# A change to a kernel

A Trainium2 kernel in raw Bass. Each change is traced through the code before it is run; then its result is given, and at the end why.

## The inputs

From the reference program:

~~~python
D_MODEL = 1024
BATCH = 1
SEQ = 1024
DEPTH = 1
N_MIXERS = 2
EPS = 1e-6
GDN_QK_HEADS = 8
GDN_V_HEADS = 16
GDN_HEAD_DIM = 128
GDN_CONV = 4
GDN_CHUNK = 64
GDN_QK_W = GDN_QK_HEADS * GDN_HEAD_DIM
GDN_V_W = GDN_V_HEADS * GDN_HEAD_DIM
GDN_CONV_W = 2 * GDN_QK_W + GDN_V_W
GDN_IN = GDN_CONV_W + GDN_V_W + 2 * GDN_V_HEADS
NSA_HEADS = 16
NSA_GROUPS = 4
NSA_HPG = NSA_HEADS // NSA_GROUPS
NSA_HEAD_DIM = 64
NSA_CMP_LEN = 32
NSA_CMP_STRIDE = 16
NSA_SLC_LEN = 64
NSA_TOP_K = 8
NSA_WINDOW = 512
NSA_QBLOCK = 128
NSA_Q_W = NSA_HEADS * NSA_HEAD_DIM
NSA_KV_W = NSA_GROUPS * NSA_HEAD_DIM
NSA_IN = 2 * NSA_Q_W + 6 * NSA_KV_W + 3 * NSA_HEADS
REL_BUCKETS = 32
REL_MAX_DIST = 128
NEG_INF = -1e30
N_HEADS_A = 4
HEAD_DIM_A = 64
W_A = N_HEADS_A * 2 * HEAD_DIM_A
N_HEADS_B = 4
HEAD_DIM_B = D_MODEL // 8
W_B = N_HEADS_B * HEAD_DIM_B
CONV_W = 4
Q_BLOCK = 128
MLSTM_CHUNK = 64
N_IN = 4 * W_A + 5 * W_B + 2 * N_HEADS_B + 2 * D_MODEL
_drawn_inputs = setup_inputs
def setup_inputs(seed=0):
    out = dict(first_inputs(seed))
    for name, value in second_inputs(seed + 1).items():
        if name != "x":
            out[name + "_2"] = value
    return out
def setup_inputs(seed=0):
    import zlib
    import numpy as np
    out = dict(_drawn_inputs(seed))
    spreads = {}
    factors = {'ada_b': 3.06}
    for name, (base, spread) in spreads.items():
        noise = np.random.default_rng([zlib.crc32(name.encode()), seed]).standard_normal(out[name].shape)
        drawn = base * np.exp(spread * noise) if base else spread * noise
        out[name] = jnp.asarray(drawn.astype(out[name].dtype))
    for name, factor in factors.items():
        out[name] = (out[name] * factor).astype(out[name].dtype)
    return out
~~~

## The kernel

This version passes the check below. Parts that the changes do not touch are left out, as marked.

~~~python
from contextlib import ExitStack
import numpy as np
import concourse.bass as bass
from concourse import mybir
F32 = mybir.dt.float32
F32R = mybir.dt.float32r
ALU = mybir.AluOpType
ACT = mybir.ActivationFunctionType
AX = mybir.AxisListType.X
P = 128
D = 1024
T = 1024
KD = D // P
# ... lines 14 to 16 left out
QK_HEADS = 8
V_HEADS = 16
DH = 128
# ... lines 20 to 24 left out
HB = 4
TAPS = 4
NEG = -1.0e30
EXP_LN = "natural_log_exp_and_others"
def bc(ap, axis, n):
    ap = ap.unsqueeze(axis)
    shape = list(ap.shape)
    shape[axis] = n
    return ap.broadcast_to(shape)
def stage_norm(nc, ctx, io, keep):
    own = ExitStack()
    with own:
# ... lines 37 to 40 left out
        sem = nc.alloc_semaphore
# ... lines 42 to 99 left out
        def scalar(act):
            act.wait_ge(small_in, 48)
            nc.scalar.activation(cond[:], c_col[:], ACT.Silu).then_inc(cond_done, 1)
# ... lines 103 to 115 left out
            for k in range(KD):
# ... lines 117 to 123 left out
                nc.scalar.activation(h_hi[:, k, :], h[:, k % 3, :], ACT.Copy).then_inc(hi_done, 1)
# ... lines 125 to 149 left out
        def vector(dve, split):
# ... lines 151 to 184 left out
            modulate(slice(0, FIRST), ps_first, 0)
# ... lines 186 to 188 left out
            modulate(slice(FIRST, KD), ps_mod, 1)
# ... lines 190 to 195 left out
            for k in range(KD - GATE_LATE, KD):
                add_up(ada_g, gate_in, acc_g, gacc_done, k)
        def vector_gate(dve):
            dve.wait_ge(mod_ready, 3)
            nc.vector.tensor_tensor(keep["gate"][:], ps_gate[:, 0:KD], ada_b[:, 2 * KD:3 * KD], ALU.add
# ... lines 201 to 212 stand in the diff
        j, h = s[1:3]
# ... lines 214 to 226 stand in the diff
                behind.append((total, ("nsum",) + w))
                behind.append((scale, ("norm",) + w))
    def send(n):
        nonlocal sent, behind
        for _ in range(min(n, len(slices) - sent)):
            s = slices[sent]
            if s[2:] == (0, 1):
                out.append(("split", s[1]))
            elif s[2:] == (0, 2):
                out.append(("weights", s[1]))
            out.append(s)
            sent += 1
            behind = [(n - 1, x) for n, x in behind]
            out.extend(x for n, x in sorted(behind, key=lambda e: e[0]) if n <= 0)
            behind = [(n, x) for n, x in behind if n > 0]
            if s[3] == KD - 1:
                finish(s)
    g = i - 1
    if i == 0:
        send(2 * 2 * KD)
        out.extend([("gcols",), ("bcast", 0)])
        send(14)
        out.append(("edge", 0))
        for b in range(4):
            for what in ("decay", "dexp"):
                out.append((what, 0, b))
                send(2)
        send(len(slices))
        return out + [x for n, x in sorted(behind, key=lambda e: e[0])]
    if i == 1:
        out.append(("reset", 0))
        send(2)
        out.append(("queries", 0))
        for b in range(4):
            out.extend([("gram", 0, b), ("grammul", 0, b)])
            send(2)
        for b in range(4):
            out.extend([("vcols", 0, b), ("kcols", 0, b), ("vmul", 0, b), ("kmul", 0, b)])
            send(1)
    ahead = i < QK_HEADS
    out.append(("lanes_in",))
    send(AHEAD - sent)
    for q in range(LANE_STEPS):
        out.append(("lane", q))
        send(5)
# ... lines 272 to 278 stand in the diff
        out.append(("merge", q))
        send(4)
    if ahead:
        out.append(("dexp", i, 0))
    for c in range(NT):
# ... lines 284 to 300 left out
    send(len(slices))
    return out + [x for n, x in sorted(behind, key=lambda e: e[0])]
def stage_deltanet(nc, ctx, io, keep, norm):
    own = ExitStack()
    with own:
# ... lines 306 to 309 left out
        sem = nc.alloc_semaphore
        h_hi, h_lo, ident, ones = keep["h_hi"], keep["h_lo"], keep["ident"], keep["ones"]
        w_raw, w_hi, w_lo, tri, conv_w, adt = (keep[n] for n in ("w_raw", "w_hi", "w_lo", "tri", "conv_w", "adt"))
        pre = sb("pre", [P, 2, TAPS - 1 + T])
# ... lines 314 to 334 left out
        eg = sb("eg", [P, NT, V_HEADS])
        nbe = sb("nbe", [P, NT, V_HEADS])
# ... lines 337 to 339 left out
        p_job = [ps("p_job0"), ps("p_job1")]
        p_mone, p_mtwo, p_turn, p_pre = ps("p_mone"), ps("p_mtwo"), ps("p_turn"), ps("p_pre")
        p_head = [ps("p_head0"), ps("p_head1")]
        p_query = [p_mone, p_mtwo]
        grow = vb[:].rearrange("p a b c -> p (a b c)")[:, 0:T]
# ... lines 345 to 351 stand in the diff
        half_done = sem("b_half"); evac_done = sem("b_evac"); conv_step = sem("b_conv")
        pad_set = sem("b_pad"); silu_done = sem("b_silu")
        nsq_done = sem("b_nsq"); nss_done = sem("b_nss"); nln = sem("b_nln"); nexp = sem("b_nexp"); nmul = sem("b_nmul")
        z_stored = sem("b_zst")
        g_act = sem("b_gact"); g_dve = sem("b_gdve"); g_pe = sem("b_gpe"); g_out = sem("b_gout")
        rows_in = sem("b_rows")
        diff_done = sem("b_diff"); mask_done = sem("b_mask"); decay_done = sem("b_decay"); dbeta_done = sem("b_dbeta")
        edge_dve = sem("b_edged"); edge_act = sem("b_edgea"); gl_done = sem("b_gl"); qexp = sem("b_qexp"); qd_done = sem("b_qd")
        gram_ready = sem("b_gram"); gram_used = sem("b_gramu")
        v_ready = sem("b_vr"); vb_done = sem("b_vb"); k_ready = sem("b_kr"); kd_done = sem("b_kd")
        relayed = sem("b_relay"); al_in = sem("b_alin"); eye_in = sem("b_eyein"); lane_done = sem("b_lane")
        turned = sem("b_turned"); ul_out = sem("b_ulout"); diag_in = sem("b_diag"); u_zero = sem("b_uzero")
# ... lines 364 to 366 left out
        o_stored = [sem("b_os0"), sem("b_os1")]
        N_LANE = 2 * (BLK - 1)
        N_DIAG = 16 * (2 * NB - 1)
        N_ACT, N_DVE = 5, 4
        Uu = U[:].rearrange("p c a t -> p (c a) t")
# ... lines 372 to 378 stand in the diff
            return (NT * i + c) % SLOTS
        def gams(i, b):
            return gam[:, slot(i, 2 * b):slot(i, 2 * b) + 2]
        def job_bank(J, h):
# ... lines 383 to 390 stand in the diff
            return bank[lo:hi, 0:(n1 - n0) * w].rearrange("p (u t) -> p u t", t=w)
        with nc.Block() as block:
            @block.sync
            def _(sp):
                def load(J):
# ... lines 396 to 406 left out
                for i in range(N_IT):
                    g = i - 1
                    for s in plans[i]:
                        if s[0] == "weights" and 2 < job(i, s[1]) + 2 < N_JOBS:
                            load(job(i, s[1]) + 2)
                        elif s[0] == "bcast":
                            if i == 0:
                                sp.wait_ge(g_dve, 11)
                                sp.wait_ge(g_act, 5)
                                sp.dma_start(io["grows"][0:V_HEADS, :], grow[0:V_HEADS, :]).then_inc(g_out, 16)
                                sp.dma_start(io["grows"][V_HEADS:2 * V_HEADS, :], grow[32:48, :]).then_inc(g_out, 16)
# ... lines 418 to 423 left out
                            for kind in range(2):
                                for a in range(2):
                                    r = kind * V_HEADS + 2 * i + a
                                    sp.dma_start(rows[:, kind, a, :], io["grows"][r:r + 1, :].broadcast_to([P, T])
                                                 ).then_inc(rows_in, 16)
                        elif s[0] == "grammul":
# ... lines 430 to 433 left out
                            for n in range(NB):
                                first = n * 2 * NT + 4 * b
                                sp.dma_start(io["a_lanes"][first:first + 4].rearrange("u s t -> s u t"),
# ... lines 437 to 458 left out
                                sp.dma_start(TD[blk(n), :, cut], io["t_lanes"][n * 2 * NT:(n + 1) * 2 * NT].rearrange(
                                    "u t s -> t u s")).then_inc(diag_in, 16)
                            for n in range(NB):
                                sp.dma_start(Uu[blk(n), :, blk(n)], io["u_lanes"][n * 2 * NT:(n + 1) * 2 * NT].rearrange(
                                    "u s t -> s u t")).then_inc(diag_in, 16)
# ... lines 464 to 470 stand in the diff
                            sp.dma_start(io["o_scr"][2 * g:2 * g + 2, :, c * P:(c + 1) * P].rearrange("a p t -> p a t"),
                                         oT[:, c % 2]).then_inc(o_stored[c % 2], 16)
                sp.wait_ge(z_stored, 16 * V_HEADS)
                for q in range(2):
                    sp.wait_ge(o_stored[q], 16 * QK_HEADS * NT // 2)
            @block.gpsimd
            def _(pool):
                pool.wait_ge(norm["gate_set"], 7)
                nc.gpsimd.memset(U[:], 0.0).then_inc(u_zero, 1)
                nc.gpsimd.memset(TD[:], 0.0).then_inc(u_zero, 1)
                pool.wait_ge(cst, 48)
                for i in range(N_IT):
# ... lines 483 to 508 left out
            def _(act):
                def evac(J, h, func=ACT.Copy):
                    act.wait_ge(half_done, 2 * J + h + 1)
                    nc.scalar.activation(pre[:, J % 2, TAPS - 1 + h * HALF:TAPS - 1 + (h + 1) * HALF], job_bank(J, h)[:],
                                         func).then_inc(evac_done, 1)
                norm["scalar"](act)
                def first_tap(i, j):
                    nc.scalar.activation(conv_dst(i, j), pre[:, job(i, j) % 2, 0:T], ACT.Copy,
# ... lines 517 to 521 left out
                evac(0, 0)
                evac(0, 1)
                act.wait_ge(evac_done, 2)
                nc.scalar.activation(gt0[0:48, :], pre[0:48, 0, TAPS - 1:], ACT.Identity, scale=adt[0:48, 2:3],
                                     bias=adt[0:48, 1:2]).then_inc(g_act, 1)
                evac(1, 0)
                evac(1, 1)
                act.wait_ge(evac_done, 4)
# ... lines 530 to 536 left out
                for i in range(N_IT):
                    g = i - 1
                    for s in plans[i]:
                        if s[0] == "evac":
                            j, h = s[1:]
                            J = job(i, j)
                            if J == 1:
                                continue
                            if h == 0:
                                if J == 2:
# ... lines 547 to 557 stand in the diff
                                                 ).then_inc(g_act, 1)
                            act.wait_ge(g_act, 6)
                            nc.scalar.activation(eg[:], cols[:, :, 32:48], ACT.Exp).then_inc(g_act, 1)
                        elif s[0] == "tap" and s[2] == 0 and i + s[1]:
                            j = s[1]
                            act.wait_ge(evac_done, 2 * job(i, j) + 2)
# ... lines 564 to 572 left out
                        elif s[0] == "silu":
                            j = s[1]
                            act.wait_ge(conv_step, 16 * i + 4 * (j + 1))
                            nc.scalar.activation(conv_dst(i, j), conv_dst(i, j), ACT.Silu).then_inc(silu_done, 1)
# ... lines 577 to 619 left out
                        elif s[0] == "merge":
                            q = s[1]
                            act.wait_ge(merge_ready, 4 * g + q + 1)
                            if q == 0:
                                act.wait_ge(nmul, 4 * min(i + 1, QK_HEADS))
                                nc.scalar.activation(PM[32:64, :, 0:BLK], grid(p_mone, 32, 64, BLK, 0, 16),
                                                     ACT.Copy).then_inc(merge_act, 1)
                            elif q == 1:
                                nc.scalar.activation(TD[32:64, :, 0:BLK], grid(p_turn, 32, 64, BLK, 0, 16),
                                                     ACT.Copy, scale=-1.0).then_inc(merge_act, 1)
                                nc.scalar.activation(Uu[0:32, :, 32:64], grid(p_turn, 0, 32, BLK, 0, 16),
                                                     ACT.Copy, scale=-1.0).then_inc(merge_act, 1)
                            elif q == 2:
                                nc.scalar.activation(PM[64:128, 0:8, :], grid(p_mone, 64, 128, 2 * BLK, 0, 8),
                                                     ACT.Copy).then_inc(merge_act, 1)
                            else:
                                nc.scalar.activation(Uu[0:64, 0:8, 64:128], grid(p_turn, 0, 64, 2 * BLK, 0, 8),
                                                     ACT.Copy, scale=-1.0).then_inc(merge_act, 1)
                        elif s[0] == "solve":
# ... lines 639 to 641 left out
                            for a in range(2):
                                act.wait_ge(solve_ready, 2 * m + a + 1)
                                nc.scalar.activation(vn[:, a, :], p_head[a][:, P:2 * P], ACT.Copy).then_inc(vn_done, 1)
                        elif s[0] == "write":
# ... lines 646 to 650 left out
                            nc.scalar.activation(oT[:, c % 2].rearrange("p a c -> p (a c)"), p_query[c % 2][:, 0:256],
                                                 ACT.Copy).then_inc(o_done, 1)
            @block.tensor
            def _(pe):
                def piece(J, h, k):
                    if h == 0 and k == 0:
                        pe.wait_ge(w_lo_done, J + 1)
                    if k == 0 and J >= 2:
# ... lines 659 to 666 stand in the diff
                    last = nc.tensor.matmul(bank, lo, h_hi[:, k, cut], start=False, stop=(k == KD - 1))
                    if k == KD - 1:
                        last.then_inc(half_done, 1)
                def first_pieces(k):
                    for J in range(2):
# ... lines 672 to 674 left out
                for i in range(N_IT):
                    g = i - 1
                    for s in plans[i]:
                        if s[0] == "slice":
                            if job(i, s[1]) > 1:
                                piece(job(i, s[1]), s[2], s[3])
# ... lines 681 to 697 left out
                        elif s[0] == "gram":
# ... lines 699 to 702 left out
                            for t in range(2):
                                c = slice((2 * b + t) * P, (2 * b + t + 1) * P)
# ... lines 705 to 722 left out
                                        qv[:, 1 + a, (2 * b + t) * P:(2 * b + t + 1) * P], ident[:])
                            last.then_inc(v_ready, 1)
                        elif s[0] == "kcols":
                            p, b = s[1:]
                            pe.wait_ge(nmul, 4 * (p + 1))
# ... lines 728 to 734 stand in the diff
                            last.then_inc(k_ready, 1)
                        elif s[0] == "merge":
                            q = s[1]
                            pe.wait_ge(merge_act, N_ACT * g + (0, 1, 2, 4)[q])
                            pe.wait_ge(merge_dve, N_DVE * g + q)
                            if q == 0:
# ... lines 741 to 744 left out
                                else:
                                    pe.wait_ge(kd_done, 4)
# ... lines 747 to 786 left out
                        elif s[0] == "write":
# ... lines 788 to 790 left out
                            pe.wait_ge(kd_done, 4 * (g + 1))
# ... lines 792 to 802 left out
            def _(dve):
# ... lines 804 to 812 left out
                for q in range(2):
                    nc.vector.memset(pre[:, q, 0:TAPS - 1], 0.0).then_inc(pad_set, 1)
# ... lines 815 to 821 left out
                def tap(i, j, q):
                    dst = conv_dst(i, j)
                    dve.wait_ge(conv_step, 16 * i + 4 * j + q)
                    nc.vector.scalar_tensor_tensor(dst, pre[:, job(i, j) % 2, q:q + T], conv_w[:, i, j, q:q + 1], dst,
# ... lines 826 to 830 left out
                for q in range(1, TAPS):
# ... lines 832 to 840 left out
                for t in range(NT):
                    c = slice(t * P, (t + 1) * P)
                    nc.vector.tensor_tensor_scan(grow[32:48, c], ones[32:48, :], gt1[32:48, c], 0.0,
                                                 ALU.mult, ALU.add).then_inc(g_dve, 1)
                for i in range(N_IT):
                    g = i - 1
                    for s in plans[i]:
                        if s[0] == "split" and 2 < job(i, s[1]) + 1 < N_JOBS:
                            split(job(i, s[1]) + 1)
# ... lines 850 to 875 left out
                        elif s[0] == "edge":
                            p = s[1]
                            dve.wait_ge(rows_in, 64 * (p + 1))
                            if p >= 1:
                                dve.wait_ge(kd_done, 4 * p)
# ... lines 881 to 911 left out
                        elif s[0] == "kmul":
# ... lines 913 to 917 left out
                            nc.vector.tensor_tensor(
                                kd[:, 2 * b:2 * b + 2],
                                bc(k_bank(p)[:, 0:256].rearrange("p (t c) -> p t c", t=2), 2, 2),
                                bc(edl[:, 2 * b:2 * b + 2, :], 3, P), ALU.mult).then_inc(kd_done, 1)
# ... lines 922 to 940 left out
                        elif s[0] == "merge":
                            q = s[1]
                            dve.wait_ge(merge_ready, 4 * g + q + 1)
                            if q == 0:
                                dve.wait_ge(nmul, 4 * min(i + 1, QK_HEADS))
# ... lines 946 to 986 left out
def stage_out(nc, io, keep, own):
    if True:
        def sb(name, shape, dt=F32):
            return own.enter_context(nc.sbuf_tensor(name, shape, dt))
        sem = nc.alloc_semaphore
        h_hi, h_lo, ones, eps, ident = (keep[n] for n in ("h_hi", "h_lo", "ones", "eps", "ident"))
        y2_hi = sb("y2_hi", [P, V_HEADS - KD - 2, T], F32R)
        y2_lo = sb("y2_lo", [P, V_HEADS - KD - 2, T], F32R)
# ... lines 995 to 1028 left out
        steps = [(q, n) for q in range(len(CH_PASS)) for n in range(V_HEADS)]
        first_ch = [sum(CH_PASS[:q]) for q in range(len(CH_PASS))]
        def sync(sp, next_load):
# ... lines 1032 to 1040 left out
            for m in range(len(steps)):
                if m < V_HEADS:
# ... lines 1043 to 1045 left out
                    sp.dma_start(zb[:, m % 3, :], io["z_scr"][m]).then_inc(oz_in[m % 3], 16)
# ... lines 1047 to 1060 left out
        def scalar(act):
            def squares(k):
                act.wait_ge(both_set, 5)
                act.wait_ge(bank_used, 2 * (k + 1))
                for r in range(2):
                    if 2 <= k < KD - 1:
                        act.wait_ge(added, 2 * (k - 2) + r + 1)
                    elif k < 2:
                        act.wait_ge(ylo_done, V_HEADS)
                        act.wait_ge(ss_done, V_HEADS)
# ... lines 1071 to 1084 left out
            for n in range(V_HEADS):
# ... lines 1086 to 1093 left out
                if n + 1 < V_HEADS:
                    square(n + 1)
                act.wait_ge(y_done, n + 1)
                nc.scalar.activation(y(0, n), zb[:, n % 3, :], ACT.Copy).then_inc(yhi_done, 1)
# ... lines 1098 to 1105 left out
            for k in range(KD):
                act.wait_ge(hh, k + 1)
                nc.scalar.activation(h_hi[:, k, :], hn[k % 3], ACT.Copy).then_inc(hhi, 1)
                if k == 1:
                    act.wait_ge(y_done, V_HEADS)
# ... lines 1111 to 1118 left out
            for i in range(2):
                nc.scalar.activation(keep["rin_col"][:, 4 * i:4 * i + 4], p_ss[i][:, 0::P], ACT.Copy
# ... lines 1121 to 1123 left out
        def tensor(pe, next_pieces):
# ... lines 1125 to 1134 left out
            def final_sums(r, part):
                bank = (p_s2, p_ss)[r]
                src = (total, sq, zb)[part]
                if part == 0:
                    pe.wait_ge(added, 2 * (KD - 3) - 1 + r)
                    pe.wait_ge(ln_done, 2 * V_HEADS)
# ... lines 1141 to 1148 left out
            for m, (q, n) in enumerate(steps):
                if q == 2 and n == V_HEADS - 1:
# ... lines 1151 to 1154 left out
                for c in range(CH_PASS[q]):
                    if q == 0 and c == 2 and n + 2 < V_HEADS:
                        sums(n + 2)
                    hi, lo = w_hi[:, m % 2, c * P:(c + 1) * P], w_lo[:, m % 2, c * P:(c + 1) * P]
                    for i in range(2):
# ... lines 1160 to 1162 left out
                        cut = slice(i * HALF, (i + 1) * HALF)
                        nc.tensor.matmul(bank[:], hi, y(0, n)[:, cut], start=(n == 0), stop=False)
                        nc.tensor.matmul(bank[:], hi, y(1, n)[:, cut], start=False, stop=False)
                        last = nc.tensor.matmul(bank[:], lo, y(0, n)[:, cut], start=False,
                                                stop=(n == V_HEADS - 1))
# ... lines 1168 to 1182 left out
        def vector(dve, next_split):
            def drain(q):
                dve.wait_ge(w_used, V_HEADS * (q + 1))
                dve.wait_ge(x_in, 16)
                for c in range(CH_PASS[q]):
                    ch = first_ch[q] + c
                    for i in range(2):
                        cut = slice(i * HALF, (i + 1) * HALF)
# ... lines 1191 to 1227 left out
            for m, (q, n) in enumerate(steps):
# ... lines 1229 to 1234 left out
                if q == 0:
                    dve.wait_ge(yhi_done, n + 1)
                    nc.vector.tensor_tensor(y(1, n), z, y(0, n).bitcast(F32), ALU.subtract).then_inc(ylo_done, 1)
                    if n + 1 < V_HEADS:
# ... lines 1239 to 1243 left out
            dve.wait_ge(w_used, 2 * V_HEADS + KD + 2)
# ... lines 1245 to 1265 left out
def mix_jobs():
    gates = [(name, head) for head in range(HB) for name in MIX_GATES]
    out = []
    for i, n in enumerate(GATE_SHARE):
        at = sum(GATE_SHARE[:i])
        out.append(([(name, i) for name in MIX_INPUTS] if i < HB else []) + gates[at:at + n])
    return out
MIX_JOBS = mix_jobs()
MIX_LIST = [("if", 0)] + [job for jobs in MIX_JOBS for job in jobs]
MIX_AT = {job: J for J, job in enumerate(MIX_LIST)}
SCORES = [(t, a) for t in range(NT) for a in range(t // 4 + 1)]
def mix_plan(i):
    recurs = i > 0
    slices = [("slice", MIX_AT[job], h, k) for job in MIX_JOBS[i] for h in range(2) for k in range(KD)]
# ... lines 1280 to 1303 left out
    total = sum(weight(s) for s in steps)
    out, sent, passed = [], 0, 0
    def send(upto):
        nonlocal sent, behind
        while sent < min(upto, len(slices)):
            s = slices[sent]
            if s[2:] == (0, 2):
                out.append(("weights", s[1]))
            out.append(s)
            sent += 1
            behind = [(n - 1, x) for n, x in behind]
            out.extend(x for n, x in behind if n <= 0)
            behind = [(n, x) for n, x in behind if n > 0]
            if s[3] == KD - 1:
                out.append(("evac", s[1], s[2]))
                if s[2] == 1:
                    name = MIX_LIST[s[1]][0]
                    if name in ("qb", "kb"):
                        j = ("qb", "kb").index(name)
                        behind += [(1 + 2 * q, ("tap", j, q)) for q in range(TAPS)] + [(10, ("silu", j))]
                    if name in MIX_GATES:
                        out.append(("gstore", s[1]))
    if not recurs:
        send(6 * KD)
        out.append(("gcols",))
    for s in steps:
        out.append(s)
        if weight(s):
            passed += weight(s)
            send(passed * len(slices) // total)
    send(len(slices))
    return out + [x for n, x in behind]
def stage_mix(nc, io, keep, own):
    if True:
# ... lines 1338 to 1341 left out
        sem = nc.alloc_semaphore
# ... lines 1343 to 1345 left out
        pre = sb("m_pre", [P, TAPS - 1 + T])
        conv_w = sb("m_conv_w", [P, HB, 2, TAPS])
# ... lines 1348 to 1391 left out
        N_IT = HB + 1
        plans = [mix_plan(i) for i in range(N_IT)]
        order = [ordinals(p) for p in plans]
        N_JOBS = len(MIX_LIST)
        NSC = 2 * len(SCORES)
        NTURN = sum((i + 4) // 4 for i in range(NT))
        cst = sem("d_cst"); lq_in = sem("d_lq")
        w_in = sem("d_w"); w_hi_done = sem("d_whi"); w_lo_done = sem("d_wlo")
        half_done = sem("d_half"); evac_done = sem("d_evac"); conv_step = sem("d_conv"); silu_done = sem("d_silu")
# ... lines 1401 to 1413 left out
        def job(i, j):
            return MIX_AT[(MIX_INPUTS[j], i)]
        def job_bank(J, h):
            return p_sc[:, h * HALF:(h + 1) * HALF] if J == 1 else p_job[h][:]
        def load(sp, J):
            if J >= 1:
                sp.wait_ge(w_lo_done, J)
            sp.dma_start(w_raw[:], io["w2"][J] if J < N_JOBS else io["w3"][0]).then_inc(w_in, 16)
# ... lines 1422 to 1429 left out
        def piece(pe, J, h, k):
            if h == 0 and k == 0:
                pe.wait_ge(w_lo_done, J + 1)
            if k == 0 and J >= 2:
                pe.wait_ge(evac_done, 2 * (J - 1) + h + 1 if J > 2 else h + 1)
            cut = slice(h * HALF, (h + 1) * HALF)
# ... lines 1436 to 1442 left out
        def sync(sp, next_load):
# ... lines 1444 to 1447 left out
            sp.wait_ge(evac_done, 2)
            sp.dma_start(r_i[0:4, :], pre[32:36, TAPS - 1:]).then_inc(i_moved, 16)
            for i in range(N_IT):
# ... lines 1451 to 1454 left out
                for s in plans[i]:
# ... lines 1456 to 1474 left out
                    elif s[0] == "gstore":
                        name, head = MIX_LIST[s[1]]
                        sp.wait_ge(evac_done, 2 * s[1] + 2)
# ... lines 1478 to 1486 left out
        def gpsimd(pool):
            for i in range(N_IT):
# ... lines 1489 to 1494 left out
        def scalar(act):
            def evac(J, h, out, func=ACT.Copy, scale=1.0):
                act.wait_ge(half_done, 2 * J + h + 1)
                nc.scalar.activation(out[:, h * HALF:(h + 1) * HALF], job_bank(J, h), func,
                                     scale=scale).then_inc(evac_done, 1)
            nc.scalar.preload_act_table_set(EXP_LN)
            evac(0, 0, pre[:, TAPS - 1:])
            evac(0, 1, pre[:, TAPS - 1:])
# ... lines 1503 to 1508 left out
            for i in range(N_IT):
                g = i - 1
                o, n = order[i]
                for s in plans[i]:
                    if s[0] == "evac":
                        J, h = s[1:]
                        name, head = MIX_LIST[J]
                        if name == "qa":
                            if h == 0 and i >= 2:
                                act.wait_ge(sc_ready, NSC * (i - 1))
                            evac(J, h, qa[:, i % 2, :], ACT.Copy, -(DA ** -0.5))
                        elif name == "ka":
                            evac(J, h, ka[:, i % 2, :])
                        elif name == "va":
                            if h == 0 and i >= 1:
                                act.wait_ge(cols_ready, 6 * i)
                            evac(J, h, vaT)
                        elif name == "vb":
                            evac(J, h, vbT)
                        elif name in ("qb", "kb"):
# ... lines 1529 to 1534 left out
                            evac(J, h, pre[:, TAPS - 1:])
                        else:
# ... lines 1537 to 1539 left out
                            evac(J, h, gt, ACT.Sigmoid if name == "ob" else ACT.Silu)
                    elif s[0] == "gcols":
                        act.wait_ge(g_pe, 1)
                        nc.scalar.activation(cols[:, 0], p_t[0][:, 0:32].rearrange("p (t h) -> p t h", h=HB),
                                             ACT.Copy).then_inc(g_act, 1)
                        nc.scalar.activation(cols[:, 1], p_t[0][:, 32:64].rearrange("p (t h) -> p t h", h=HB),
                                             ACT.Exp, scale=-1.0).then_inc(g_act, 1)
                    elif s[0] == "silu":
                        dst = (qb, kb)[s[1]][:, i % 2, :]
                        act.wait_ge(conv_step, 8 * i + 4 * (s[1] + 1))
                        nc.scalar.activation(dst, dst, ACT.Silu).then_inc(silu_done, 1)
# ... lines 1551 to 1577 left out
                    elif s[0] == "blend":
# ... lines 1579 to 1582 left out
                        nc.scalar.activation(sc[:, t % 2, 1, 0:w], sc[:, t % 2, 1, 0:w], ACT.Copy,
                                             scale=r1[:, t % 2:t % 2 + 1]).then_inc(p1_done, 1)
                    elif s[0] == "cols":
# ... lines 1586 to 1590 left out
                        cut = slice(4 * h, 4 * h + 4)
                        if w == 0:
                            if g >= 1:
                                act.wait_ge(app_ready, NT * g)
                            nc.scalar.activation(va[:, cut, :], src, ACT.Copy).then_inc(cols_done, 1)
                        elif w == 1:
# ... lines 1597 to 1599 left out
                            nc.scalar.activation(v1[:, cut, 0:P], src, ACT.Copy).then_inc(cols_done, 1)
                        else:
                            act.wait_ge(edge_act, 2 * g + 1)
                            for t in range(4):
                                last = nc.scalar.activation(kw[:, 4 * h + t, :], bank[:, t * P:(t + 1) * P], ACT.Copy,
                                                            scale=wk[:, 4 * h + t:4 * h + t + 1])
                            last.then_inc(cols_done, 1)
                    elif s[0] == "turn":
# ... lines 1608 to 1613 left out
                        nc.scalar.activation(PT[:, 4 * q:4 * q + nb, :].rearrange("p b c -> p (b c)"),
                                             p_t[o[s] % 2][:, 0:nb * P], ACT.Copy).then_inc(turn_cp, 1)
                    elif s[0] == "update":
# ... lines 1617 to 1621 left out
                        nc.scalar.activation(hb[:], p_u[:, 0:P], ACT.Copy, scale=den[:, 1:2]).then_inc(hb_done, 1)
                    elif s[0] == "out":
# ... lines 1624 to 1630 left out
                        nc.scalar.activation(hT[:, c * P:(c + 1) * P], p_u[:, 256:256 + P],
                                             ACT.Copy).then_inc(out_cp, 1)
        def tensor(pe):
            for i in range(N_IT):
                g = i - 1
                o, n = order[i]
                for s in plans[i]:
                    if s[0] == "slice":
# ... lines 1639 to 1648 left out
                    elif s[0] == "cols":
                        w, h = s[1:]
                        m = 6 * g + o[s]
                        pe.wait_ge(evac_done, 2 * job(g, 5) + 2)
# ... lines 1653 to 1664 left out
                    elif s[0] == "score":
                        t, a = s[1:]
                        m = NSC * g + 2 * o[s]
                        pe.wait_ge(evac_done, 2 * job(g, 1) + 2)
# ... lines 1669 to 1671 left out
                        for c in range(2):
                            half = slice(DA * c, DA * (c + 1))
# ... lines 1674 to 1698 left out
                    elif s[0] == "sim":
# ... lines 1700 to 1705 left out
                        cut = slice(c * P, (c + 1) * P)
# ... lines 1707 to 1726 left out
        def vector(dve):
            nc.vector.memset(pre[:, 0:TAPS - 1], 0.0).then_inc(set_up, 1)
# ... lines 1729 to 1737 left out
            dve.wait_ge(evac_done, 2)
            nc.vector.tensor_scalar(r_lf[0:4, :], pre[0:4, TAPS - 1:], bif[0:4, 0:1], None, ALU.add
# ... lines 1740 to 1751 left out
            for t in range(NT):
                c = slice(t * P, (t + 1) * P)
# ... lines 1754 to 1760 left out
            for t in range(1, NT):
                c = slice(t * P, (t + 1) * P)
# ... lines 1763 to 1769 left out
            for i in range(N_IT):
                g = i - 1
                o, n = order[i]
                for s in plans[i]:
                    if s[0] == "weights" and 2 < s[1] + 1:
                        split(dve, s[1] + 1)
                    elif s[0] == "tap":
# ... lines 1777 to 1779 left out
                        if q == 0:
                            dve.wait_ge(evac_done, 2 * job(i, 3 + j) + 2)
                            if i >= 2:
                                dve.wait_ge(sim_ready, NT * (i - 1))
                            nc.vector.tensor_scalar(dst, pre[:, 0:T], conv_w[:, i, j, 0:1], None,
                                                    ALU.mult).then_inc(conv_step, 1)
                        else:
                            dve.wait_ge(conv_step, base + q)
                            nc.vector.scalar_tensor_tensor(dst, pre[:, q:q + T], conv_w[:, i, j, q:q + 1], dst,
# ... lines 1789 to 1880 left out
    return {"sync": sync, "gpsimd": gpsimd, "scalar": scalar, "tensor": tensor, "vector": vector, "load": load,
            "split": split, "piece": piece, "jobs": N_JOBS, "low_made": w_lo_done, "evacuated": evac_done,
            "jobs_done": half_done, "taps": conv_step, "state": c_done}
MERGE_JOBS = ([("ga", c) for c in range(KD)] + [("gb", 0)]
              + [job for c in range(1, KD) for job in (("gb", c), ("ab", c - 1))] + [("ab", KD - 1)])
def stage_merge(nc, io, keep, own, mix):
    if True:
# ... lines 1888 to 1891 left out
        sem = nc.alloc_semaphore
# ... lines 1893 to 1920 left out
        at = {job: J for J, job in enumerate(MERGE_JOBS)}
# ... lines 1922 to 1927 left out
        def load(sp, J):
            if J >= 3:
                sp.wait_ge(w_lo_done, J - 2)
            elif J == 2:
                sp.wait_ge(mix["low_made"], mix["jobs"] + 1)
# ... lines 1933 to 1975 left out
        def scalar(act):
# ... lines 1977 to 1990 left out
            def merged_hi(k):
                act.wait_ge(m3, k + 1)
                nc.scalar.activation(h_hi[:, k, :], mg[:, k, :], ACT.Copy).then_inc(mg_hi, 1)
            def wo_part(k):
                act.wait_ge(wo_in[k], 16)
                nc.scalar.activation(y_hi[:, k, :], wo_raw[k], ACT.Copy).then_inc(wo_hi, 1)
# ... lines 1997 to 2044 left out
        def tensor(pe):
# ... lines 2046 to 2053 left out
            def three(bank, J, k, hi_rhs, lo_rhs, first, final):
                hi, lo = w_hi[:, 1 - J % 2, k * P:(k + 1) * P], w_lo[:, 1 - J % 2, k * P:(k + 1) * P]
                nc.tensor.matmul(bank, hi, hi_rhs, start=first, stop=False)
                nc.tensor.matmul(bank, hi, lo_rhs, start=False, stop=False)
                return nc.tensor.matmul(bank, lo, hi_rhs, start=False, stop=final)
            for J, (what, c) in enumerate(MERGE_JOBS):
                if J:
                    pe.wait_ge(w_lo_done, J)
                else:
                    pe.wait_ge(mix["low_made"], mix["jobs"] + 1)
                    pe.wait_ge(mix["evacuated"], 2 * mix["jobs"])
                if what == "ab":
# ... lines 2066 to 2070 left out
                    for q in range(2):
                        for i in range(2):
                            cut = slice(i * HALF, (i + 1) * HALF)
# ... lines 2074 to 2079 left out
                else:
# ... lines 2081 to 2083 left out
                    for i in range(2):
                        cut = slice(i * HALF, (i + 1) * HALF)
# ... lines 2086 to 2101 left out
            for t in range(NT):
                cut = slice(t * P, (t + 1) * P)
# ... lines 2104 to 2107 left out
                for k in range(KD):
# ... lines 2109 to 2111 left out
                    for i in range(2):
                        c = slice(i * HALF, (i + 1) * HALF)
# ... lines 2114 to 2123 left out
        def vector(dve):
            def split(J):
# ... lines 2126 to 2128 left out
                else:
                    dve.wait_ge(mix["jobs_done"], 2 * mix["jobs"])
# ... lines 2131 to 2170 left out
            for J in range(KD, NJ):
# ... lines 2172 to 2177 left out
                if what == "ab":
# ... lines 2179 to 2184 left out
                    for i in range(2):
                        cut = slice(i * HALF, (i + 1) * HALF)
                        last = nc.vector.tensor_tensor(mg[:, c, cut], banks[4 + i][:], mg[:, c, cut], ALU.mult)
                    last.then_inc(m1, 1)
                    for i in range(2):
                        cut = slice(i * HALF, (i + 1) * HALF)
# ... lines 2191 to 2200 left out
            for t in range(NT):
# ... lines 2202 to 2204 left out
                for i in range(2):
                    c = slice(i * HALF, (i + 1) * HALF)
# ... lines 2207 to 2215 left out
                for i in range(2):
                    c = slice(i * HALF, (i + 1) * HALF)
# ... lines 2218 to 2223 left out
def stage_after(nc, ctx, io, keep):
    first, second, third = ExitStack(), ExitStack(), ExitStack()
    with ExitStack() as front:
# ... lines 2227 to 2229 left out
        with first:
            out = stage_out(nc, io, keep, first)
# ... lines 2232 to 2263 left out
def _tiles(w, starts, width=P):
    k = w.shape[0] // P
    out = []
    for cols in starts:
        pieces, at = [], 0
        for place, first, n in cols:
            if place > at:
                pieces.append(np.zeros((w.shape[0], place - at), w.dtype))
            pieces.append(w[:, first:first + n])
# ... lines 2273 to 2292 left out
def _layout(inputs):
    a = {k: np.asarray(v) for k, v in inputs.items()}
    qk, vw = QK_HEADS * DH, V_HEADS * DH
    first = [[(0, 2 * qk + 2 * vw, 16), (32, 2 * qk + 2 * vw + 16, 16)]]
    conv = []
    for g in range(QK_HEADS + 1):
        if g < QK_HEADS:
# ... lines 2300 to 2307 stand in the diff
    at2 = {"qa": 0, "ka": wa, "va": 2 * wa, "za": 3 * wa, "qb": 4 * wa, "kb": 4 * wa + wb, "vb": 4 * wa + 2 * wb,
           "ob": 4 * wa + 3 * wb, "zb": 4 * wa + 4 * wb}
    second = [[(0, gates2 + HB, HB), (32, gates2, HB)]]
    second += [[(0, at2[name] + head * P, P)] for name, head in MIX_LIST[1:]]
    win2, cqk = a["w_in_2"][0], a["conv_qk_2"][0]
# ... lines 2313 to 2317 left out
    m = {
# ... lines 2319 to 2323 left out
        "w1": _tiles(a["gdn_w_in"][0], first),
# ... lines 2325 to 2344 left out
def build(nc, io):
    with ExitStack() as ctx:
# ... lines 2347 to 2355 left out
        with nc.cleanup_on_exit(), ExitStack() as front:
            for name, shape, dt in (("w_raw", [P, KD * P], F32), ("w_hi", [P, 2, KD * P], F32R),
                                    ("w_lo", [P, 2, KD * P], F32R), ("tri", [P, P], F32),
                                    ("conv_w", [P, QK_HEADS, 4, TAPS], F32), ("adt", [P, 3], F32)):
# ... lines 2360 to 2362 left out
SCRATCH = {
    "grows": (2 * V_HEADS, T),
# ... lines 2365 to 2367 left out
    "z_scr": (V_HEADS, P, T),
    "o_scr": (V_HEADS, P, T),
# ... lines 2370 to 2379 left out
    io = {}
    for name, a in arrays.items():
        io[name] = nc.dram_tensor("in_" + name, a.shape, F32, kind="ExternalInput").ap()
    for name, shape in SCRATCH.items():
        io[name] = nc.dram_tensor(name, shape, F32, kind="Internal").ap()
# ... lines 2385 to 2388 left out
~~~

## The check

Each version is built for the chip and then run in the instruction-level simulator with its race detector on. The run must end, and the outputs must be finite and agree with the reference within bounds. A version can fail by a data race, a semaphore race, a deadlock, NaN or inf, wrong values, a read of memory that it has not written, or a refusal by the build. The simulator fills memory that was never written with NaN and refuses most reads of bytes that still belong to an earlier tile.

## Change 1, to the kernel above

~~~diff
--- before.py
+++ after.py
@@ -201,12 +201,19 @@
                                     ).then_inc(mod_done, 1)
     return {"sync": sync, "scalar": scalar, "tensor": tensor, "vector": vector, "vector_gate": vector_gate, "tensor_gate": tensor_gate,
             "gate_set": mod_done, "gates_added": gacc_done}
-JOBS = 6
+N_CONV = [4] * QK_HEADS + [0]
+Z_SHARE = (0, 2, 2, 1, 2, 1, 2, 1, 5)
+CARRIED = (3, 5, 7)
+JOB_AT = [1 + sum(N_CONV[:i]) + sum(Z_SHARE[:i]) for i in range(QK_HEADS + 2)]
 SLOTS = NT + 2
 AHEAD = 10
 def plan(i):
-    jobs = (list(range(4)) if i < QK_HEADS else []) + (list(range(4, JOBS)) if i else [])
-    slices = [("slice", j, h, k) for j in jobs for h in range(2) for k in range(KD)]
+    halves = [(j, h) for j in range(N_CONV[i] + Z_SHARE[i]) for h in range(2)]
+    if i in CARRIED:
+        halves = [(-1, 1)] + halves
+    if i + 1 in CARRIED:
+        halves.pop()
+    slices = [("slice", j, h, k) for j, h in halves for k in range(KD)]
     out, behind = [], []
     sent = 0
     def finish(s):
@@ -214,13 +221,13 @@
         out.append(("evac", j, h))
         if h == 0:
             return
-        if j < 4:
+        if 0 <= j < N_CONV[i]:
             for q in range(TAPS):
                 behind.append((1 + q, ("tap", j, q)))
             behind.append((15, ("silu", j)))
-        if j >= 4:
+        else:
             out.append(("zstore", j))
-        if j == 1:
+        if j == 1 and N_CONV[i]:
             for m, (square, total, scale) in enumerate(((1, 5, 6), (7, 11, 14), (17, 22, 23), (24, 28, 30))):
                 w = (m // 2, m % 2)
                 behind.append((square, ("nsquare",) + w))
@@ -272,7 +279,7 @@
         if ahead and q == 2:
             out.append(("bcast", i))
     out.extend([("lanes_out",), ("diag_in",)])
-    send(80 - sent)
+    send(len(slices) - 16 - sent)
     if ahead:
         out.append(("decay", i, 0))
     for q in range(4):
@@ -345,7 +352,7 @@
         gt0 = vb[:].rearrange("p a b c -> p (a b c)")[:, T:2 * T]
         gt1 = kd[:].rearrange("p a b c -> p (a b c)")[:, 0:T]
         N_IT = QK_HEADS + 1
-        N_JOBS = 1 + JOBS * QK_HEADS
+        N_JOBS = JOB_AT[-1]
         plans = [plan(i) for i in range(N_IT)]
         cst = sem("b_cst")
         w_in = sem("b_w_in"); w_hi_done = sem("b_w_hi"); w_lo_done = sem("b_w_lo")
@@ -372,7 +379,7 @@
         atu = at[:].rearrange("p c a t -> p (c a) t")
         TL = AL
         def job(i, j):
-            return JOBS * i - 1 + j - (4 if i == QK_HEADS else 0) if i else 1 + j
+            return JOB_AT[i] + j
         def conv_dst(i, j):
             return (qv[:, 0, :], kT[:, i % 2, :], qv[:, 1, :], qv[:, 2, :])[j]
         def slot(i, c):
@@ -383,8 +390,13 @@
             return (p_mone, p_mtwo)[h] if J == 1 else p_job[h]
         def k_bank(p):
             return p_job[1] if p else p_mone
+        def z_head(i, j):
+            return job(i, j) - 1 - sum(N_CONV[:i + (j >= 0)])
+        def first_right(J):
+            return [i for i in range(2, N_IT) if J == JOB_AT[i] - (i in CARRIED)]
         def before(J):
-            return ((J + 1) // JOBS, (J + 1) % JOBS) if J > JOBS - 2 else (0, J - 1)
+            i = max(i for i in range(N_IT) if JOB_AT[i] <= J)
+            return i, J - JOB_AT[i]
         def blk(n):
             return slice(n * BLK, (n + 1) * BLK)
         def grid(bank, lo, hi, w, n0, n1):
@@ -464,7 +476,7 @@
                         elif s[0] == "zstore":
                             J = job(i, s[1])
                             sp.wait_ge(evac_done, 2 * J + 2)
-                            sp.dma_start(io["z_scr"][2 * g + s[1] - 4], pre[:, J % 2, TAPS - 1:]).then_inc(z_stored, 16)
+                            sp.dma_start(io["z_scr"][z_head(i, s[1])], pre[:, J % 2, TAPS - 1:]).then_inc(z_stored, 16)
                         elif s[0] == "write":
                             g, c = i - 1, s[1]
                             sp.wait_ge(o_done, NT * g + c + 1)
@@ -547,11 +559,11 @@
                                     act.wait_ge(g_act, 2)
                                 elif J > 2:
                                     it, jt = before(J - 2)
-                                    if jt < 4:
+                                    if jt < N_CONV[it]:
                                         act.wait_ge(conv_step, 16 * it + 4 * (jt + 1))
                                     else:
-                                        act.wait_ge(z_stored, 16 * (2 * (it - 1) + jt - 3))
-                            evac(J, h, ACT.Silu if j >= 4 else ACT.Copy)
+                                        act.wait_ge(z_stored, 16 * (z_head(it, jt) + 1))
+                            evac(J, h, ACT.Copy if 0 <= j < N_CONV[i] else ACT.Silu)
                         elif s[0] == "gcols":
                             act.wait_ge(g_pe, 1)
                             nc.scalar.activation(cols[:].rearrange("p a b -> p (a b)"), p_turn[:], ACT.Copy
@@ -659,8 +671,8 @@
                         pe.wait_ge(evac_done, 2 * (J - 1) + h + 1 if J > 2 else h + 1)
                     cut = slice(h * HALF, (h + 1) * HALF)
                     hi, lo = w_hi[:, J % 2, k * P:(k + 1) * P], w_lo[:, J % 2, k * P:(k + 1) * P]
-                    if h == 1 and k == 0 and J > JOBS and J % JOBS == JOBS - 1:
-                        pe.wait_ge(kd_done, 4 * (J // JOBS + 1))
+                    if h == 1 and k == 0 and first_right(J):
+                        pe.wait_ge(kd_done, 4 * first_right(J)[0])
                     bank = job_bank(J, h)[:]
                     nc.tensor.matmul(bank, hi, h_hi[:, k, cut], start=(k == 0), stop=False)
                     nc.tensor.matmul(bank, hi, h_lo[:, k, cut], start=False, stop=False)
@@ -728,7 +740,7 @@
                             if b >= 1:
                                 pe.wait_ge(kd_done, 4 * p + b)
                             elif p >= 1:
-                                pe.wait_ge(evac_done, 2 * job(p, JOBS - 1) + 2)
+                                pe.wait_ge(evac_done, 2 * JOB_AT[p + 1] - (p + 1 in CARRIED))
                             for t in range(2):
                                 last = nc.tensor.transpose(k_bank(p)[:, t * P:(t + 1) * P],
                                                            kT[:, p % 2, (2 * b + t) * P:(2 * b + t + 1) * P], ident[:])
@@ -2300,8 +2312,7 @@
             own = [g * P, qk + g * P, 2 * qk + 2 * g * P, 2 * qk + (2 * g + 1) * P]
             conv.append(own)
             first += [[(0, c, P)] for c in own]
-        if g:
-            first += [[(0, 2 * qk + vw + (2 * (g - 1) + q) * P, P)] for q in range(2)]
+        first += [[(0, 2 * qk + vw + (sum(Z_SHARE[:g]) + q) * P, P)] for q in range(Z_SHARE[g])]
     cw = a["gdn_conv_w"][0]
     wa, wb = HA * 2 * DA, HB * DH
     gates2 = 4 * wa + 5 * wb
~~~

### Trace

1. Hunks in order.
   - Module: `JOBS = 6` becomes `N_CONV`, `Z_SHARE`, `CARRIED`, `JOB_AT`; `plan` builds `(j, h)` halves and can move a half to the next iteration.
   - `finish`: conv and z jobs are told apart by `N_CONV[i]`; norms run only where conv jobs exist.
   - Sends before the merges: 80 becomes `len(slices) - 16`.
   - `N_JOBS = JOB_AT[-1]`; `job` returns `JOB_AT[i] + j`.
   - New `z_head` and `first_right`; new `before`.
   - sync: row of `z_scr`. scalar: waits on `conv_step` / `z_stored`, and the evacuation function.
   - tensor: `kd_done` wait in `piece`, `evac_done` wait in `kcols`; bank `p_job[1]`.
   - `_layout`: order of z tiles in `w1`.

2. Job numbers. `JOB_AT` = 1, 5, 11, 17, 22, 28, 33, 39, 44, 49. The old `N_JOBS` was 1 + 6*8 = 49, so the count is kept. `Z_SHARE` sums to 16 = `V_HEADS`. `N_CONV` has nine entries for nine plans, so indexing stays in range up to i = 8.

3. Slices. i=0: 64. i=1: 96. i=2: 96 - 8 = 88, dropping job 16's right half. i=3: 8 + 80 = 88, starting with `(-1, 1)`. i=4 to 7: 88 each by the same alternation (jobs 27 and 38 carried). i=8: 80. `job(3, -1)` = 16, `job(5, -1)` = 27, `job(7, -1)` = 38, the jobs whose half was popped. The global order of (J, h, k) stays ascending, so the ordinal waits `half_done >= 2J+h+1` and `evac_done >= 2(J-1)+h+1` keep their meaning.

4. Weights. Is a split or load lost for a carried job? `split` and `weights` are emitted at `s[2:] == (0, 1)` and `(0, 2)`, both in the left half, which stays in iteration i-1. Job 16 still emits split(17) and load(18), each once; `(-1, 1)` emits neither. The body of `split` is left out, but ascending job order gives it the same sequence of J. Slot J % 2 is not rewritten until split(18), emitted at job 17 h=0 k=1, after all of job 16's slices.

5. Layout. For g=1 the tiles are four conv and z 0, 1 (jobs 9, 10); g=2: conv 11..14, z 2, 3 (jobs 15, 16); g=3: conv 17..20, z 4 (job 21); g=8: z 11..15 (jobs 44..48). Now `z_head`: (1,4) gives 9-1-8 = 0; (2,4) gives 15-1-12 = 2; (3,-1) gives 16-1-12 = 3, because `j >= 0` is False and `N_CONV[:3]` sums to 12; (3,4) gives 21-1-16 = 4; (5,-1) gives 27-1-20 = 6; (7,-1) gives 38-1-28 = 9; (8,0) gives 44-1-32 = 11; (8,4) gives 15. Every row of `z_scr` is written once, and the total 16*16 matches the final `z_stored` wait.

6. Reuse of `pre`. `evac(J, 0)` calls `before(J - 2)`. J=3: (0, 0), `conv_step >= 4`. J=11: before(9) = (1, 4), `z_stored >= 16`. J=17: before(15) = (2, 4), `>= 48`. J=18: before(16) = (2, 5), `z_head` 3, `>= 64`; that store is `zstore(-1)` of plan 3, emitted after slice 8, ahead of evac(18, 0). J=22: before(20) = (3, 3), `conv_step >= 64`, the last tap of iteration 3, emitted at slice 76 of 88. J=46: before(44) = (8, 0), `>= 192`. All producers come earlier in plan order.

7. Can `z_stored` be met by a mixture? Two stores can be in flight: job 10's store may be issued before job 9's completes, and `evac(11, 0)` waits for 16. The Trainium skill's DMA page warns that two DMAs sharing one semaphore can fill each other's count. The old plan had the same pair (jobs 9 and 10, same threshold), and its check raised nothing. What the change adds is z followed by z (evac(46, 0) waits for head 11 while head 12 may be in flight); a third cannot be issued, since its evacuation waits on the first. Depth remains two. The physical hazard remains open; the kind of overlap is not new.

8. Evacuation function. `0 <= j < N_CONV[i]` gives Copy; j = -1 and every j in i=8 give Silu. Job 16's left half in plan 2 (j=5) is Silu as well, so both halves agree. `finish` emits `zstore` only for h = 1, so job 16 stores once, in plan 3, after `evac_done >= 34`, covering both halves.

9. Bank `p_job[1]`, shared with `k_bank(p)` for p >= 1. `kcols(2, 0)` waits `2*17 - 1` = 33, evac(16, 0); the last right half in the bank is job 15's, evacuated at count 32. Waiting for 34 would deadlock, but the subtraction avoids it. p=1 waits 22, p=4 waits 55, p=7 waits 88; each is reached within its own plan, since the sends before and between merges total `len(slices)`.

10. The other direction: the first right half after those transposes. `first_right` hits J = 11, 16, 22, 27, 33, 38, 44 for i = 2..8, giving `kd_done` 8, 12, 16, 20, 24, 28, 32. Job 16 right is the very first slice group of plan 3 and needs heads 0..2, 12 increments. Could `kmul(2, 3)` be emitted later than that? The loop body is left out; the old J=17 right half needed 12 as well and lay inside the first ten slices sent by `AHEAD` or just after, and the `write` wait on `4 * (g + 1)` needs head g complete. Head 7 brings the total to 32, so the last wait can be met.

11. Do merges overtake the norms? `merge` 0 waits `nmul >= 4*(i+1)`. In a carried plan job j=1 ends at slice 40 and its last norm has delay 30, so it is emitted after slice 70. The send before the merges reaches at least 88 - 16 = 72. In plan 2 the norm comes at 62; in plan 1 at 62 against 80. The margin is two slices, but it holds.

12. Later consumers of v. In plan 3 job j=3 ends at 72, taps at 73..76, silu at 87. The fourth `send(4)` reaches 88, so silu is emitted before the chunk loop that holds the transposes. Tap q of DVE lies between merges, and its inputs lie earlier in the plan, so no cycle arises.

13. Parity. `job(i, 0)` was odd for i >= 1 and is now 22 or 28 in some plans. Printed users take `job(i, j) % 2` or `J % 2`: taps, `evac`, `zstore`, `piece`. The last job is still 48. Any parity fixed in left-out lines is not visible.

14. Weighing. The riskiest new access is the carried right half writing `p_job[1]` at the head of plans 3, 5 and 7; it is closed by `pe.wait_ge(kd_done, 4 * first_right(J)[0])`, with the reverse closed by the `- (p + 1 in CARRIED)` term. Next is the two-slice norm margin, which holds. No fault follows from the printed lines, so the forecast is a pass, with residual risk in the left-out plan lines.

Verdict before the run: it passes the check (chance of passing: 85 in 100).

### Result

The version failed with a semaphore race.

~~~text
SemaphoreRace: SP (I-705) increments semaphore 146:b_zst from 192 to 208 and is not ordered after Activation (I-2376)'s wait for it >= 192, which can be met by SP (I-701) (incremented it to 192) and also by this update: on hardware the wait may pass after either.
~~~

## Trying a fix

Step 7 found this overlap but left it open. I-2376 is the Activation wait for 192 ahead of `evac(46, 0)`; SP's I-701 stores head 11, and I-705, raising `b_zst` to 208, stores head 12. Each store must follow its predecessor's completion; one wait in `zstore` covers every pair.

~~~diff
--- before.py
+++ after.py
@@ -477,4 +477,5 @@
                             J = job(i, s[1])
                             sp.wait_ge(evac_done, 2 * J + 2)
+                            sp.wait_ge(z_stored, 16 * z_head(i, s[1]))
                             sp.dma_start(io["z_scr"][z_head(i, s[1])], pre[:, J % 2, TAPS - 1:]).then_inc(z_stored, 16)
                         elif s[0] == "write":
~~~

The store of head n is now issued only after the count 16 * n, so its increments follow all those that an Activation wait for 16 * n counts. Heads run 0 to 15 in order, and an earlier store's completion depends on nothing later in SP's stream, so no deadlock arises. The final 256 is unchanged. A fault in the last jobs, or wrong values, hidden by this stop is the remaining risk. Chance of passing: 84 in 100.

The patched version passed the check.

The pass confirms that the added wait removes the reported race and exposes no other; the patched version was not run on a chip. It cures the fault: each store's increments follow completion of all earlier heads' stores. It gives up the overlap of successive `z_scr` stores, and SP's later work queues behind that wait. "Each store must follow its predecessor's completion" was stricter than the rule, which also allows a store ordered after the wait. Another mend is one semaphore for each slot of `pre`, as `o_stored` has one for each slot of `oT`; a wait would then count only the stores of its own slot, and stores of the two slots could still overlap.

## Why change 1 failed

For a wait for at least a count, an uncounted increment that could also meet it must be ordered after the wait or after the counted increments. Head 12's store waits only for `evac_done >= 92`, which the evacuations of job 45 meet before `evac(46, 0)`, so its increment is ordered after neither. The old kernel passed; what kept it silent is not shown.

A chip could be harmed. The Trainium skill's DMA page says a DMA's 16 increments arrive engine by engine. Early ones of head 12 can fill the count while head 11 still reads `pre`. No chip run shows this.

The trace in hindsight. Step 7 held the fault: it named `evac(46, 0)` waiting for head 11 with head 12 in flight, cited the shared-semaphore warning, and then closed on "The old plan had the same pair" and "the kind of overlap is not new". That a pass of the old kernel clears the pattern was assumed. The old code had two z stores issued before a wait that counts only the first of them only around an iteration boundary: z jobs 9 and 10 before `evac(11, 0)` in the next plan, for example, or jobs 46 and 47, from two plans, before `evac(48, 0)`. So z followed by z was not wholly new either. Plan 8 now has three such waits whose two stores both lie in that plan, for jobs 46, 47 and 48. `evac(45, 0)` is a fourth: it waits for head 10 of plan 7 while head 11 can be in flight.

Bounding the depth at two does not help, since two stores in flight are enough for the race. Step 7 also passed over `evac(17, 0)`, which waits for 48 while job 16's carried store can be in flight. The wait in the patched version orders that pair too. Step 14 then left the open hazard out of its ranking, and its "No fault follows from the printed lines" was false: the printed waits and increments give this race.

To carry over. When a schedule change moves increments of a shared counting semaphore, check for each wait for an intermediate count that every increment it does not count but that could also meet it is ordered after it, or after the increments that it counts. A similar pair in the passing kernel does not close the question.
